# A change to a kernel

A Trainium2 kernel in raw Bass. Each change is traced through the code before it is run; then its result is given, and at the end why.

## The inputs

From the reference program:

~~~python
D_MODEL = 1024
BATCH = 1
SEQ = 1024
DEPTH = 1
DEC_BATCH = 8
DEC_SEQ = 1
PAST_LEN = 4096
PAGE_SIZE = 128
N_GROUPS = 4
W_GRP = D_MODEL // N_GROUPS
HEAD_DIM = 64
H_A = W_GRP // HEAD_DIM
H_C = W_GRP // HEAD_DIM
H_M = 4
HEAD_DIM_M = W_GRP // H_M
G_B = 4
GB_DIM = W_GRP // G_B
CHUNK = 128
QBLK = 128
C_PAIRS = ((128, 1), (512, 4), (2048, 16))
C_WIN = 2048
N_MEM = 256
N_BUCKETS = 32
MAX_DIST = 2048
CONV_W = 3
D_FF = ((8 * D_MODEL // 3 + 127) // 128) * 128
FORGET_BIAS_MEAN = 2.0
EPS = 1e-6
NEG = -1e30
PROJ_WIDTHS = (W_GRP, W_GRP, W_GRP, H_A, W_GRP, W_GRP, W_GRP, W_GRP, W_GRP, W_GRP)
D_IN = sum(PROJ_WIDTHS)
kernel_name = 'hybrid_fox_sgu_dilated_mem_decoder_step'
_drawn_inputs = setup_inputs
def setup_inputs(seed: int = 0) -> dict:
    key = jax.random.key(seed)
    ks = iter(jax.random.split(key, 40))
    def nrm(shape, scale=1.0):
        return scale * jax.random.normal(next(ks), shape, jnp.float32)
    n_pages = PAST_LEN // PAGE_SIZE
    n_used = DEC_BATCH * n_pages
    n_pool = n_used + (n_used + 3) // 4
    cw = min(C_WIN, PAST_LEN)
    page_table = jax.random.permutation(next(ks), n_pool)[:n_used].reshape(DEC_BATCH, n_pages).astype(jnp.int32)
    return {
        'x_prompt': nrm((BATCH, SEQ, D_MODEL)),
        'x_sample': nrm((DEC_BATCH, DEC_SEQ, D_MODEL)),
        'mem_prompt': nrm((BATCH, N_MEM, D_MODEL)),
        'cache_a_k': nrm((DEPTH, n_pool, PAGE_SIZE, H_A, HEAD_DIM)),
        'cache_a_v': nrm((DEPTH, n_pool, PAGE_SIZE, H_A, HEAD_DIM)),
        'cache_a_logf': jax.nn.log_sigmoid(FORGET_BIAS_MEAN + nrm((DEPTH, n_pool, PAGE_SIZE, H_A))),
        'cache_c_k': nrm((DEPTH, DEC_BATCH, cw, H_C, HEAD_DIM)),
        'cache_c_v': nrm((DEPTH, DEC_BATCH, cw, H_C, HEAD_DIM)),
        'cache_mem_k': nrm((DEPTH, DEC_BATCH, N_MEM, H_M, HEAD_DIM_M)),
        'cache_mem_v': nrm((DEPTH, DEC_BATCH, N_MEM, H_M, HEAD_DIM_M)),
        'state_ffn_conv': nrm((DEPTH, DEC_BATCH, CONV_W - 1, 2 * D_FF)),
        'page_table': page_table,
        'norm_mix': 1.0 + nrm((DEPTH, D_MODEL), 0.02),
        'w_in': nrm((DEPTH, D_MODEL, D_IN), D_MODEL ** -0.5),
        'b_forget': FORGET_BIAS_MEAN + nrm((DEPTH, H_A), 0.5),
        'qk_gain': 1.0 + nrm((DEPTH, 6, HEAD_DIM), 0.02),
        'w_spatial': nrm((DEPTH, G_B, CHUNK, CHUNK), CHUNK ** -0.5),
        'b_spatial': 1.0 + nrm((DEPTH, G_B, CHUNK), 0.1),
        'rel_bias': nrm((N_BUCKETS, H_C), 0.1),
        'norm_mem': 1.0 + nrm((DEPTH, D_MODEL), 0.02),
        'w_mem_kv': nrm((DEPTH, D_MODEL, 2 * W_GRP), D_MODEL ** -0.5),
        'norm_out': 1.0 + nrm((DEPTH, D_MODEL), 0.02),
        'w_out': nrm((DEPTH, D_MODEL, D_MODEL), D_MODEL ** -0.5),
        'norm_ffn': 1.0 + nrm((DEPTH, D_MODEL), 0.02),
        'w_up': nrm((DEPTH, D_MODEL, 2 * D_FF), D_MODEL ** -0.5),
        'conv_w': nrm((DEPTH, CONV_W, 2 * D_FF), CONV_W ** -0.5),
        'conv_b': nrm((DEPTH, 2 * D_FF), 0.02),
        'w_down': nrm((DEPTH, D_FF, D_MODEL), D_FF ** -0.5),
    }
def setup_inputs(seed=0):
    import zlib
    import numpy as np
    out = dict(_drawn_inputs(seed))
    spreads = {}
    factors = {'norm_mix': 2.825,
     'norm_mem': 2.837,
     'norm_out': 3.573,
     'norm_ffn': 2.936,
     'conv_b': 5.106}
    for name, (base, spread) in spreads.items():
        noise = np.random.default_rng([zlib.crc32(name.encode()), seed]).standard_normal(out[name].shape)
        drawn = base * np.exp(spread * noise) if base else spread * noise
        out[name] = jnp.asarray(drawn.astype(out[name].dtype))
    for name, factor in factors.items():
        out[name] = (out[name] * factor).astype(out[name].dtype)
    return out
~~~

## The kernel

This version passes the check below. Parts that the changes do not touch are left out, as marked.

~~~python
import math
import numpy as np
import concourse.bass as bass
from concourse import mybir
from concourse.alu_op_type import AluOpType as ALU
from contextlib import ExitStack
P = 128
DM, SEQ, NSAMP, NMEM = 1024, 1024, 8, 256
COLS = NSAMP + SEQ
KC = DM // P
NT = SEQ // P
WG, HD, NH = 256, 64, 4
# ... lines 13 to 15 left out
PAGES, PSZ, NPOOL = 32, 128, 320
# ... lines 17 to 21 left out
BLK = [(0, 512), (512, 260), (772, 512), (1284, 512), (1796, 512)]
ATT, DIL, MEMG = 0, 1, 2
# ... lines 24 to 72 left out
def build(nc, t):
# ... lines 74 to 78 left out
    with ctx:
# ... lines 80 to 125 left out
        NW = 12
        whi, o = at("whi", [P, NW, 512], f32r, o); wlo, o = at("wlo", [P, NW, 512], f32r, o)
        wst, o = at("wst", [P, 4, 512], f32, o)
# ... lines 129 to 147 left out
        vst, o2 = at("vst", [P, 2, NT, 2 * HD + 2], f32, o2)
# ... lines 149 to 186 left out
        XP = {0: 0, 3: 1, 4: 2, 1: 3, 5: 4, 6: 5, 2: 6, 7: 7}
# ... lines 188 to 265 left out
        def S(name):
            if name not in sems:
                sems[name] = ctx.enter_context(nc.semaphore(name))
            return sems[name]
        units = [(5, 0), (5, 1)] + [(b, tt) for b in range(5) for tt in ["S"] + list(range(NT))]
        UI = {k: i for i, k in enumerate(units)}
        NU = len(units)
        prompt_no = {}
        for k in units:
            if k[1] != "S":
                prompt_no[k] = len(prompt_no)
        bank = {k: (6 if k[1] == "S" else (prompt_no[k] + 2 * (k[0] in (2, 3, 4))) % 4) for k in units}
        WID = [w for _, w in BLK] + [512]
        NORM = {0: (0, 8, 0), 3: (0, 8, 2), 4: (256, 4, 4), 5: (0, 4, 5)}
        COPY = {1: (0, 256), 4: (0, 256), 5: (256, 256)}
        norm_units = [k for k in units if k[0] in NORM]
        NI = {k: i for i, k in enumerate(norm_units)}
# ... lines 283 to 288 stand in the diff
            return NSAMP if k[1] == "S" else P
        def xwhere(i):
            c0, w = ((516, NMEM), (0, 516), (516, 516))[i // 8]
# ... lines 292 to 298 left out
        POS = {5: 0, 0: 1, 1: 2, 2: 3, 3: 4, 4: 5}
        WAT = [WID[b] for b in (5, 0, 1, 2, 3, 4)]
        def prev_in_bank(k):
            same = [m for m in units[:UI[k]] if bank[m] == bank[k]]
# ... lines 303 to 305 left out
        def zdst(k):
# ... lines 307 to 309 left out
            return zo[:, prompt_no[k] % 4, :]
        def chunk_turns():
            turns = {u: [] for u in range(-1, NU)}
            for b in range(1, 5):
                for kc in range(KC):
                    turns[UI[(b - 1, kc if kc < 4 else 7)]].append(POS[b] * KC + kc)
            return turns
        CT = chunk_turns()
        CT_load = {u: [q + 4 for q in CT[u] if q + 4 < 6 * KC] for u in range(NU)}
        n_out = {0: 2, 1: 1, 2: 1, 3: 2, 4: 2, 5: 2}
        NKP = 48
        k_room = {u: 0.0 for u in range(NU)}
        for u_, (b_, t_) in enumerate(units):
# ... lines 323 to 325 left out
        K_AT = {u: [] for u in range(NU)}
        acc_, n_ = 0.0, 0
        for u_ in range(NU):
            acc_ += k_room[u_]
            while n_ < NKP and acc_ * NKP >= (n_ + 1) * sum(k_room.values()) * 0.999:
                K_AT[u_].append(n_)
                n_ += 1
        assert n_ == NKP
        BIAS_PART = {units[units.index((0, 5)) + 1 + q]: q for q in range(4)}
        K_ASK = {u: [n + 4 for n in K_AT.get(u - 1, ()) if n + 4 < NKP] for u in range(NU)}
        NKA = NSAMP * PAGES // 4
# ... lines 337 to 339 left out
        o_ka = t["o_ka"]; o_va = t["o_va"]; o_kc = t["o_kc"]; o_vc = t["o_vc"]; o_mk = t["o_mk"]; o_mv = t["o_mv"]
        def load_pages(sp, pool, seq, group, slot, pages=range(4), dst=ring, sem="ring_ld"):
# ... lines 342 to 354 left out
        CROWS = [128, 96, 96]
        cm = [(DIL, c, b0) for b0 in (0, 4) for c in range(3)] + [(MEMG, c, b0) for b0 in (0, 4) for c in range(2)]
        NCM = len(cm)
        def cm_load(sp, dst, i, sem, key):
            g, c, b0 = cm[i]
            if g == DIL:
                src = ck_rows(t["cache_c_" + key], c, b0)
                n = CROWS[c]
            else:
                src = t["cache_mem_" + key][0, b0:b0 + 4, c * P:(c + 1) * P].rearrange("b r h e -> r b (h e)")
                n = P
            sp.dma_start(dst[0:n], src).then_inc(sem, 16)
        HEADS = [(ATT, hh) for hh in range(NH)] + [(MEMG, 0), (MEMG, 2)] + [(DIL, hh) for hh in range(NH)]
        PAIR = [0, 0, 1, 1, 2, 3, 4, 4, 5, 5]
        PAIR_GROUP = [ATT, ATT, MEMG, MEMG, DIL, DIL]
        STEPS = len(HEADS) * NT
# ... lines 371 to 377 left out
        p_no = {x: n + 1 for n, x in enumerate(PROD)}
# ... lines 379 to 385 left out
        g_end = {d: max(n for n in range(NG) if d in GRAN[n][0]) for d in range(KC)}
        XT = [7, 6, 5, 4, 3, 2, 1, 0, "S"]
        SX = {0: 0, 2: 1, 3: 2, 1: 3}
# ... lines 389 to 395 stand in the diff
            return HEADS[H][0] != MEMG
        def prep_piece(H, s):
            if H + 1 >= len(HEADS):
# ... lines 399 to 404 left out
        def qtile(g):
            H, s = divmod(g, NT)
            return s if not two(H) else ALTERNATE_0[s] if H == 0 else ALTERNATE[s] if H + 1 < len(HEADS) else NT - 1 - s
        big_to = [0]
        for g_ in range(STEPS):
            big_to.append(big_to[-1] + (nblk(g_) > 4))
        FIRST = {"k0": 4, "k1": 5, "q1": 6, "q0": 7}
        prep_list = [(H, p) for H in range(len(HEADS)) for p in ((PREP_TWO if two(H) else PREP_MEM).values() if H else FIRST)]
        PN = {k: i + 1 for i, k in enumerate(prep_list)}
        def pbank(H, piece):
            return FIRST[piece] if H == 0 else 7 if (H, piece) == (1, "k0") else 3
        NVA = NSAMP * PAGES // 4
        NV = NVA + NCM
        def vset(k):
            if k < NVA:
                return k // 8, k % 8 == 0, k % 8 == 7
            i = k - NVA
# ... lines 422 to 428 stand in the diff
            [C0 + (k - VM) * 25 // (NV - VM) for k in range(VM, NV)]
        for k_ in range(32, NVA):
            v_step[k_] = max(v_step[k_], M0 + 6)
        V_AT = {}
        for k_, g_ in enumerate(v_step):
            V_AT.setdefault(g_, []).append(k_)
        def v_total(k):
            return 16 * (k // 4 + 1)
        def k_total(n):
            return 64 * (n // 4 + 1) if n < NKA else 64 * (NKA // 4) + 16 * ((n - NKA) // 4 + 1)
        SET_END = {}
# ... lines 440 to 449 stand in the diff
        def _(sp):
            sp.dma_start(prm_a[:, :], t["prm"][:, 0:PR["gain"][1]]).then_inc(S("prm_ld"), 16)
            def w_load(q):
                b, kc = divmod(q, KC)
                b -= 1
                src = t["w_in"][0, kc * P:(kc + 1) * P, BLK[b][0]:BLK[b][0] + WID[b]] if b >= 0 else \
# ... lines 456 to 458 left out
                sp.dma_start(wst[:, q % 4, 0:WID[b]], src).then_inc(S(f"stage_ld{q % 4}"), 16)
# ... lines 460 to 476 left out
            def outputs(k):
                b, tt = k
                n = prompt_no[k]
                z = zo[:, n % 4, :]
                r = slice(tt * P, (tt + 1) * P)
                so = S(f"zo_out{n % 4}")
                if b == 2:
                    sp.wait_ge(S("ob_ready"), tt + 1)
                    sp.dma_start(scr_b[r, :], ob[:, tt % 2, :]).then_inc(S(f"ob_out{tt % 2}"), 16)
                    return
                if b in NORM:
                    sp.wait_ge(S("zo_dve"), NI[k] + 1)
                if b in COPY:
                    sp.wait_ge(S("act_z"), UI[k] + 1)
# ... lines 491 to 496 stand in the diff
                grp, par = PAIR_GROUP[hp], hp % 2
                nk = 2 if grp == MEMG else NT
                qd, kd = (qst0, kst0) if hp == 0 else (qst[:, par], kst[:, par])
                sp.dma_start(qd[:, :, :], pair(scr_q[grp], hp % 2)).then_inc(S(f"qk_ld{par}"), 16)
                sp.dma_start(kd[:, 0:nk, :], pair((o_ka, o_kc, o_mk)[grp], hp % 2)).then_inc(S(f"qk_ld{par}"), 16)
            def toe_load(dst, row, sem):
                r = row + 3 if row else 0
                src = scr_r[r:r + 1, 0:SEQ]
                sp.dma_start(dst, bass.AP(src.tensor, src.offset, [[1, P], [1, SEQ]])).then_inc(S(sem), 16)
            def k_load(n):
                sp.wait_ge(S("k_used"), n - 3)
                if n < NKA:
                    load_pages(sp, kpool, n // 8, n % 8, n % 4)
                else:
                    cm_load(sp, ring[:, n % 4], n - NKA, S(f"ring_ld{n % 4}"), "k")
            for u, k in enumerate(units):
# ... lines 513 to 515 left out
                if k == (0, 5):
# ... lines 517 to 519 left out
                    for s4 in range(4):
                        load_pages(sp, kpool, 0, s4, s4)
                if k == (2, 2):
                    for s4 in range(4):
                        uses = [m for m in prompt_no if prompt_no[m] % 4 == s4 and m[0] in (0, 5)]
                        sp.wait_ge(S(f"zo_out{s4}"), 16 * sum(n_out[m[0]] for m in uses))
                    sp.wait_ge(S("lft_pe"), 10)
                    qk_load(0)
                if u >= 2 and units[u - 2][1] != "S" and units[u - 2][0] != 2:
                    outputs(units[u - 2])
                if u >= 4 and units[u - 4][1] != "S" and units[u - 4][0] == 2:
                    outputs(units[u - 4])
# ... lines 532 to 540 left out
                if k == (4, 1):
                    sp.wait_ge(S("w_split"), 6 * KC)
                    sp.wait_ge(S("rdram"), 32)
# ... lines 544 to 549 stand in the diff
                        for i, part in enumerate(parts):
# ... lines 551 to 576 stand in the diff
                    sp.dma_start(scr_qs[2], zs[:, BLK[4][0] + WG:BLK[4][0] + 2 * WG]).then_inc(S("qs_dram"), 16)
                    sp.dma_start(t["o_zs"], zs[:, :]).then_inc(S("out"), 16)
                if g == 4:
                    v_load(1)
# ... lines 581 to 588 left out
                if s == 0 and H in (2, 3, 4, 6):
                    sp.wait_ge(S("p_tp"), PN[{2: (1, "q0"), 3: (3, "q0"), 4: (4, "q1"), 6: (5, "q1")}[H]])
                    qk_load({2: 2, 3: 3, 4: 4, 6: 5}[H])
                if s == 3 and H in (2, 4, 5, 6):
                    sp.wait_ge(S("s_pv"), 8 * H)
                    v_load({2: 2, 4: 3, 5: 4, 6: 5}[H])
                if g == 33:
                    sp.wait_ge(S("k_used"), NKA)
                    sp.wait_ge(S("qb_ld"), 32)
                    sp.dma_start(qb[:, :, :], bass.AP(scr_qs.tensor, scr_qs[2].offset, [[0, P], [1, 8 * WG]])).then_inc(S("qb_ld"), 16)
                if g - 2 in CMK_AT and CMK_AT[g - 2] + 4 < NCM:
                    k_load(NKA + 4 + CMK_AT[g - 2])
# ... lines 601 to 612 left out
            sp.wait_ge(S("k_used"), NKA + NCM)
# ... lines 614 to 636 left out
            sp.wait_ge(S("s_pv"), STEPS)
# ... lines 638 to 680 left out
            def down_load(n):
# ... lines 682 to 685 left out
                src = dnL[fa_:fb_, :, dd[0] * P:dd[0] * P + w].rearrange("f p c -> p f c")
                dst = dnr[n % 2][:, 0:(fb_ - fa_) * w].rearrange("p (f c) -> p f c", c=w)
                sp.dma_start(dst, src).then_inc(S(f"wgt_ld{n % 2}"), 16)
# ... lines 689 to 736 left out
            def wait(self, name, c):
                if c > self.cur.get(name, 0):
                    self.cur[name] = c
                    self.eng.wait_ge(S(name), c)
        def zview(k):
            return ps[0:rows(k), bank[k], :]
        def wait_zo_free(e, k):
            n = prompt_no[k]
            if n >= 4:
# ... lines 746 to 749 left out
                if done:
                    e.wait_ge(S(f"zo_out{n % 4}"), 16 * done)
# ... lines 752 to 761 left out
        def U3(par):
            return ps[:, 3 * par:3 * par + 3, 0:CH]
# ... lines 764 to 766 left out
        def _(pe):
# ... lines 768 to 772 left out
            for c in range(3):
                n = CROWS[c]
                o_ = NR + sum(CROWS[:c])
# ... lines 776 to 806 left out
            def sgu(tt):
# ... lines 808 to 814 left out
                v = zo[:, prompt_no[k] % 4, WG:2 * WG]
# ... lines 816 to 820 left out
            def prep(H, piece):
                hp, i = PAIR[H], int(piece[1])
                src = (qst if piece[0] == "q" else kst)[:, hp % 2]
                bank_ = pbank(H, piece)
                if hp == 0:
                    src = qst0 if piece[0] == "q" else kst0
                T_.wait(f"qk_ld{hp % 2}", 32 * (hp // 2 + 1))
                if (H, piece) == (1, "k1"):
                    T_.wait("act_z", NU)
                elif H > 0:
                    T_.wait("p_lo", PN[(H, piece)] - 1)
                nb = 2 if piece == "k0" and not two(H) else 4
                for j in range(nb):
                    m = pe.transpose(ps[:, bank_, j * P:(j + 1) * P], src[:, 4 * i + j, :], ident)
# ... lines 835 to 838 left out
            def qk(g):
                H, s = divmod(g, NT)
                W = P * nblk(g)
# ... lines 842 to 848 stand in the diff
                if s == 1 and two(H):
                    T_.wait("p_lo", PN[(H, "q0")])
                if s == 4 and not two(H):
                    T_.wait("p_lo", PN[(H, "q1")])
                if s == 0:
                    T_.wait("p_lo", PN[(H, "q1" if two(H) else "q0")])
                    if HEADS[H][0] == ATT:
                        T_.wait(f"c_ld{H % 2}", 16 * (H // 2 + 1))
                        T_.wait("q_ones", 1 if H == 0 else 3)
                    else:
                        T_.wait("q_ones", H % 2 + 4)
                slot_free(g)
                if g in (48, 60):
                    T_.wait("gmax", 3 if g == 48 else 4)
                if g == 58:
                    T_.wait("mx", 4)
                p, bank_ = H % 2, 2 * (g % 2)
                if two(H):
                    q0 = qtile(g) * P
                    for c in range(0, W, 512):
                        w = min(512, W - c)
                        out = ps[:, bank_ + c // 512, 0:w]
                        pe.matmul(out, qhl[:, p, q0:q0 + P], khh[:, p, c:c + w], start=True, stop=False)
                        i = pe.matmul(out, q1c[0:HD + 2, p, q0:q0 + P], klc[:, p, c:c + w], start=False, stop=True)
                else:
                    q_ = qhl if s < 4 else q1c
                    for a in range(2):
                        q0, c = a * 512 + (s % 4) * P, a * NMEM
                        out = ps[:, bank_, c:c + NMEM]
                        pe.matmul(out, q_[:, p, q0:q0 + P], khh[:, p, c:c + NMEM], start=True, stop=False)
                        i = pe.matmul(out, q_[0:HD + 2, p, q0:q0 + P], klc[:, p, c:c + NMEM], start=False, stop=True)
                i.then_inc(S("s_qk"), 1)
            CUT_KC = 5
            for u, k in enumerate(units):
                b, tt = k
                pk = prev_in_bank(k)
                if k == units[NU - 1]:
# ... lines 886 to 898 left out
                for kc in range(KC):
                    if tt == "S" or (b == 5 and tt == 0):
                        pe.wait_ge(S("w_split"), POS[b] * KC + kc + 1)
                    if b == 0:
# ... lines 903 to 909 stand in the diff
                    pe.matmul(out, lh, whi[:, sl, 0:w], start=(kc == 0), stop=False)
                    pe.matmul(out, lh, wlo[:, sl, 0:w], start=False, stop=False)
                    i = pe.matmul(out, ll, whi[:, sl, 0:w], start=False, stop=(kc == KC - 1))
                    if tt == NT - 1 or (b == 5 and tt == 1):
                        i.then_inc(S("w_used"), 1)
                    elif kc == KC - 1:
# ... lines 916 to 921 stand in the diff
                if k == (5, 0):
                    stats(0)
                if k == (0, "S"):
# ... lines 925 to 955 left out
                        i = pe.transpose(ps[:, 5, (j - 4) * P:(j - 3) * P], lg[:, g % 2, j * P:(j + 1) * P], ident)
                    i.then_inc(S("s_tpb"), 1)
            def pv_(g):
# ... lines 959 to 965 stand in the diff
                for j in range(nb):
                    if two(H):
                        i = pe.matmul(ps[:, 6, 0:HD + 1], pts[:, g % 2, j, :], vst[:, hp % 2, j, VCOL[H % 2]],
                                      start=(j == 0), stop=(j == nb - 1))
                    else:
                        a, m = divmod(j, 2)
                        i = pe.matmul(ps[:, 6, a * (HD + 1):(a + 1) * (HD + 1)], pts[:, g % 2, j, :], vst[:, hp % 2, m, VCOL[a]],
                                      start=(m == 0), stop=(m == 1))
                i.then_inc(S("s_pv"), 1)
            def v_sum(k):
                n, first, final = vset(k)
                T_.wait("dve_set", 7)
# ... lines 978 to 981 left out
                for q in range(4):
                    if k < NVA:
                        e_, v = sA[:, k // 8, 4 * (k % 8) + q, :], vring[:, k % 4, q, :]
                    else:
                        grp, c, b0 = cm[k - NVA]
                        nk = CROWS[c] if grp == DIL else P
                        e_, v = (sC if grp == DIL else sM)[0:nk, c, b0 + q, :], vring[0:nk, k % 4, q, :]
                    m = pe.matmul(ps[32 * q:32 * q + NH, 7, 0:WG], e_, v, start=first, stop=final)
                m.then_inc(S("v_used"), 1)
            def turn(x):
                tt = XT[x]
                T_.wait("o_scaled", x + 1)
                if x < 2:
                    T_.wait("s_nm", STEPS - 1 + x)
                if x == 2:
                    T_.wait("den_cp", 1)
                    T_.wait("s_o", STEPS)
                if x == 4:
                    T_.wait("s_eva", STEPS)
# ... lines 1001 to 1003 left out
                for j in range(KC):
                    src = oS[:, j // 2, (j % 2) * P:(j % 2 + 1) * P] if tt == "S" else oN[:, tt, j * P:(j + 1) * P]
                    m = pe.transpose(OBANK(x, r)[:, j // 4, j % 4, :], src, ident[0:r, 0:r])
                m.then_inc(S("ot_pe"), 1)
            for g in range(STEPS + 3):
                if 0 <= g - 2 < STEPS:
                    tp(g - 2)
                H, s = divmod(g, NT)
# ... lines 1012 to 1018 stand in the diff
                mine = V_AT.get(g, ())
                late = [k for k in mine if any(vset(n)[1] for n in mine if n <= k)]
# ... lines 1021 to 1023 left out
                if g == STEPS - 6:
# ... lines 1025 to 1031 left out
                if 0 <= g - 3 < STEPS:
# ... lines 1033 to 1035 left out
                if g in TURN_MAX:
                    i = TURN_MAX[g]
                    grp, a, b, bank_, c0 = GMAX[i]
                    T_.wait("pm", i + 1)
                    T_.wait("s_nm", g)
                    pe.transpose(ps[0:b - a, bank_, c0:c0 + P], small[:, grp, a:b], ident).then_inc(S("mx_pe"), 1)
                if g in SEND_MAX:
                    i = SEND_MAX[g]
                    grp, a, b, bank_, c0 = GMAX[i]
# ... lines 1045 to 1048 left out
                if STEPS - 1 <= g < STEPS + 1:
                    turn(g - STEPS + 1)
            def product(par, lhs_hi, lhs_lo, rhs_hi, rhs_lo, nk, before=None):
                for n in range(nk):
# ... lines 1053 to 1056 left out
                    for ch in range(3):
                        out = ps[:, 3 * par + ch, 0:CH]
# ... lines 1059 to 1061 left out
                        i = pe.matmul(out, lhs_lo(kc), rhs_hi(kc)[:, cs], start=False, stop=(n == nk - 1))
# ... lines 1063 to 1073 left out
            pe.wait_ge(S("s_exp"), STEPS)
# ... lines 1075 to 1172 left out
            for n, (dd, fa_, fb_) in enumerate(GRAN):
# ... lines 1174 to 1191 left out
        def _(act):
            def split_hi(q):
                w = WAT[q // KC]
# ... lines 1195 to 1201 stand in the diff
                if i >= 2 * KC:
                    act.wait_ge(S("w_used"), kc + 1)
                act.activation(hhi[:, kc, c], xslot(i), ACT.Copy, scale=gain[:, g, kc:kc + 1]).then_inc(S("x_hi"), 1)
# ... lines 1205 to 1228 left out
            act.wait_ge(S("dve_set"), 1)
            act.wait_ge(S("const_ld"), 96)
            def second_half():
                for i in range(2 * KC, 3 * KC):
                    x_hi(i)
                    x_square(i)
                    if i in (19, 20):
                        act.wait_ge(S("lft_pe"), 4 * (i - 18))
                        act.activation(lft[:, i - 19].rearrange("p h c -> p (h c)"), ps[:, 4 + i - 19, :], ACT.Copy)\
                            .then_inc(S("lft_cp"), 1)
                act.wait_ge(S("lsuf"), 1)
            def bias_copies():
                act.wait_ge(S("rdram"), 32)
                for i in range(2):
                    act.wait_ge(S("lft_pe"), 8 + i + 1)
                    for b4 in range(4):
                        v = ps[:, 4 + i, :].rearrange("p (h b g q) -> p b q g h", h=NH, b=4, q=4)[:, b4]
                        m = act.activation(bias_k[:, :, 8 * (4 * i + b4):8 * (4 * i + b4) + 8, :], v, ACT.Copy)
# ... lines 1247 to 1252 left out
            def evict(u, k):
# ... lines 1254 to 1262 left out
                act.wait_ge(S("z_done"), u + 1)
# ... lines 1264 to 1269 left out
                if b in COPY:
# ... lines 1271 to 1273 left out
                    m = act.activation(dst[:, c0:c0 + w], z[:, c0:c0 + w], ACT.Copy, scale=rx)
                if b == 2:
                    m = act.activation(dst[:, 0:512], z[:, :], ACT.Gelu_apprx_tanh, scale=rx)
                if b in NORM:
# ... lines 1278 to 1280 left out
                    if u == NU - 1:
                        act.activation(dst[:, c0:c0 + nh * HD], z[:, c0:c0 + nh * HD], ACT.Copy, scale=rx)
# ... lines 1283 to 1296 left out
                if k == (2, 4):
                    act.wait_ge(S("csum_pe"), 2)
                    act.activation(crow[:, 0, :], ps[0:32, 7, 64:64 + P], ACT.Copy).then_inc(S("crow"), 1)
                    act.activation(crow[:, 2, :], ones[0:32, :], ACT.Copy, scale=0.0).then_inc(S("crow"), 1)
# ... lines 1301 to 1305 left out
            def first_hi(piece):
                T_.wait("p_tp", PN[(0, piece)])
# ... lines 1308 to 1316 left out
            def tail_copy(i, piece):
                T_.wait("p_lo", PN[(0, piece)])
                act.activation(cut_tails[:, i, :], ps[0:HD, FIRST[piece], FREE - 512:512], ACT.Copy).then_inc(S("tail_cp"), 1)
            def tail_hi():
                T_.wait("tail_cp", 2)
                act.activation(khh[HD:P, 0, FREE:SEQ], cut_tails[:, 0, :], ACT.Copy)
                act.activation(khh[0:HD, 0, FREE:SEQ], cut_tails[:, 0, :], ACT.Copy)
                act.activation(qhl[0:HD, 0, FREE:SEQ], cut_tails[:, 1, :], ACT.Copy, scale=gcol(0, 0))
                act.activation(q1c[0:HD, 0, FREE:SEQ], cut_tails[:, 1, :], ACT.Copy, scale=gcol(0, 0)).then_inc(S("tail_hi"), 1)
            def hi(H, piece):
                T_.wait("p_tp", PN[(H, piece)])
                i, p = int(piece[1]), H % 2
                if not two(H):
                    for a in range(2):
                        r0 = a * HD
                        if piece[0] == "q":
                            m = act.activation((q1c if i else qhl)[0:HD, p, a * 512:(a + 1) * 512], ps[r0:r0 + HD, 3, 0:512], ACT.Copy,
                                               scale=gcol(H, r0))
                        else:
                            c, z = slice(a * NMEM, (a + 1) * NMEM), ps[r0:r0 + HD, 3, 0:NMEM]
                            act.activation(khh[HD:P, p, c], z, ACT.Copy)
                            m = act.activation(khh[0:HD, p, c], z, ACT.Copy)
                    m.then_inc(S("p_hi"), 1)
                    return
                c, r0 = slice(i * 512, i * 512 + 512), p * HD
                if piece[0] == "q":
                    z = ps[r0:r0 + HD, pbank(H, piece), 0:512]
                    act.activation(qhl[0:HD, p, c], z, ACT.Copy, scale=gcol(H, r0))
                    m = act.activation(q1c[0:HD, p, c], z, ACT.Copy, scale=gcol(H, r0))
                else:
                    z = ps[r0:r0 + HD, pbank(H, piece), 0:512]
                    act.activation(khh[HD:P, p, c], z, ACT.Copy)
                    m = act.activation(khh[0:HD, p, c], z, ACT.Copy)
                m.then_inc(S("p_hi"), 1)
            def ex(g):
                W = P * nblk(g)
                T_.wait("s_nm", g + 1)
                if not two(g // NT):
                    T_.wait("s_tpa", g - 1)
                if two(g // NT):
                    m = act.activation(lg[:, g % 2, 0:W], lg[:, g % 2, 0:W], ACT.Exp, scale=-1.0, bias=nm[:, g % 2, 0:1])
                else:
                    for a in range(2):
                        c = slice(a * NMEM, (a + 1) * NMEM)
                        m = act.activation(lg[:, g % 2, c], SBANK(g % 2)[:, c], ACT.Exp, bias=nm[:, g % 2, 1 + a:2 + a])
                m.then_inc(S("s_exp"), 1)
            def eva(g):
# ... lines 1364 to 1366 left out
                act.activation(pts[:, g % 2, 0:nb, :].rearrange("p b c -> p (b c)"), ps[:, 4, 0:nb * P],
                               ACT.Copy).then_inc(S("s_eva"), 1)
            def set_copy(n, k):
                T_.wait("v_used", k + 1)
                for s4 in range(4):
                    T_.wait(f"zo_out{s4}", 16 * sum(n_out[m[0]] for m in prompt_no if prompt_no[m] % 4 == s4 and m[0] != 2))
                act.activation(mkd[:, n, :], ps[:, 7, 0:WG], ACT.Copy).then_inc(S("acc_cp"), 1)
# ... lines 1374 to 1391 left out
            def w_out_hi(d):
# ... lines 1393 to 1395 left out
                act.activation(woh(d), wost(d)[:, :, :], ACT.Copy).then_inc(S("wo_hi"), 1)
            def turn_hi(x):
                r = NSAMP if XT[x] == "S" else P
                act.wait_ge(S("ot_pe"), x + 1)
                act.activation(ocols(hhi, x), OBANK(x, r), ACT.Copy).then_inc(S("o_hi"), 1)
            for piece in FIRST:
                first_hi(piece)
            tail_copy(0, "k1")
# ... lines 1404 to 1413 stand in the diff
                if 0 <= g - 2 < STEPS:
# ... lines 1415 to 1435 stand in the diff
                if g == 50:
                    samp_exp_cm(1, sC)
                    samp_exp_new()
                if g == 61:
                    samp_exp_cm(2, sM)
                if 36 <= g < 52:
                    T_.wait("ob_ld", 16)
                    T_.wait("dve_set", 7)
# ... lines 1444 to 1449 left out
            act.wait_ge(S("s_pv"), STEPS)
# ... lines 1451 to 1470 left out
            def scale_x2(d):
# ... lines 1472 to 1474 left out
                src = x2[:, XP[kc], :]
                act.activation(hgl[:, 0:COLS] if d == KC - 1 else src, src, ACT.Copy, scale=gain[:, 3, kc:kc + 1])\
                    .then_inc(S("hg"), 1)
            def x_high(dst, src):
                act.activation(dst, src, ACT.Copy).then_inc(S("mv_hi"), 1)
            def w_high(p, a, b):
                act.activation(uph[p % 2][:, a:b, :], upr[p % 2][:, a:b, :], ACT.Copy).then_inc(S("st_hi"), 1)
# ... lines 1482 to 1579 left out
            def down_hi(n):
# ... lines 1581 to 1583 left out
                act.activation(dnh[n % 2][:, 0:w], dnr[n % 2][:, 0:w], ACT.Copy).then_inc(S("st_hi"), 1)
# ... lines 1585 to 1626 left out
        def _(dve):
# ... lines 1628 to 1632 left out
            dve.memset(ssx[:, :], 1.0).then_inc(S("dve_set"), 1)
            dve.memset(fa[:, :], 0.0).then_inc(S("dve_set"), 1)
            dve.memset(epsc[:, :], EPS).then_inc(S("dve_set"), 1)
            dve.memset(lmask[:, :], 1.0).then_inc(S("dve_set"), 1)
            dve.wait_ge(S("dve_set"), 4)
            dve.memset(lmask[:, ::PAGES], 0.0).then_inc(S("dve_set"), 1)
# ... lines 1639 to 1656 left out
                    dve.tensor_copy(ssx[:, 11:14], ps[:, 7, 300:303])
                dve.tensor_copy(ssx[:, a:b], ps[:, 7, 288 + a:288 + b]).then_inc(S("st_cp"), 1)
            dve.wait_ge(S("prm_ld"), 16)
# ... lines 1660 to 1666 stand in the diff
                c, w, kc, g = xwhere(i)
                dve.scalar_tensor_tensor(out=hlo[:, kc, c], in0=xslot(i), scalar=gain[:, g, kc:kc + 1],
                                         in1=hhi[:, kc, c].bitcast(f32), op0=ALU.mult, op1=ALU.subtract)\
# ... lines 1670 to 1679 left out
            def second_half():
# ... lines 1681 to 1684 left out
                dve.wait_ge(S("dve_set"), 5)
# ... lines 1686 to 1708 left out
            def reduce_sq(k):
                c0, nh, g0 = NORM[k[0]]
                r, i = rows(k), NI[k]
                dve.wait_ge(S("act_z"), UI[k] + 1)
                if i >= 2:
                    dve.wait_ge(S("rs_norm"), i - 1)
                dve.tensor_reduce(out=ssn[0:r, i % 2, 0:nh], in_=sq[0:r, i % 2, 0:nh * HD].rearrange("p (h e) -> p h e", e=HD),
                                  axis=AX.X, op=ALU.add).then_inc(S("ss_dve"), 1)
            def finish_norm(k):
# ... lines 1718 to 1728 left out
                if k == units[NU - 1]:
# ... lines 1730 to 1745 left out
            def forget(k):
                r = rows(k)
                dve.wait_ge(S("act_z"), UI[k] + 1)
                if k[1] == "S":
                    out = fa[0:r, 32:36]
                    dve.wait_ge(S("dve_set"), 2)
# ... lines 1752 to 1793 left out
            def column_max(i):
                grp, a, b, bank_, c0 = GMAX[i]
# ... lines 1796 to 1798 left out
            def max_copy(i):
                grp, a, b, bank_, c0 = GMAX[i]
                T_.wait("mx_pe", 2 * i + 2)
                dve.tensor_copy(small[:, grp, 64 + a:64 + b], ps[:, bank_, c0 + P:c0 + P + b - a]).then_inc(S("gmax"), 1)
# ... lines 1803 to 1892 left out
            def lo(H, piece):
                T_.wait("p_hi", PN[(H, piece)])
                i, p = int(piece[1]), H % 2
                if not two(H):
# ... lines 1897 to 1906 left out
                    m.then_inc(S("p_lo"), 1)
# ... lines 1908 to 1916 left out
                m.then_inc(S("p_lo"), 1)
            def first_lo(piece):
                T_.wait("p_hi", PN[(0, piece)])
# ... lines 1920 to 1926 left out
                m.then_inc(S("p_lo"), 1)
            def tail_lo():
                T_.wait("tail_hi", 1)
                dve.tensor_tensor(klc[0:HD, 0, FREE:SEQ], cut_tails[:, 0, :], khh[0:HD, 0, FREE:SEQ].bitcast(f32), ALU.subtract)
                dve.scalar_tensor_tensor(out=qhl[HD:P, 0, FREE:SEQ], in0=cut_tails[:, 1, :], scalar=gcol(0, 0),
                                         in1=qhl[0:HD, 0, FREE:SEQ].bitcast(f32), op0=ALU.mult, op1=ALU.subtract)\
                    .then_inc(S("tail_lo"), 1)
            def score(g):
                H, s = divmod(g, NT)
                grp, hh = HEADS[H]
                W = P * nblk(g)
                T_.wait("s_qk", g + 1)
                if two(H):
                    if grp == ATT:
                        T_.wait("toeA_ld", 16)
                        bias_ = toeA[:, 0:W][:, ::-1]
                    else:
                        T_.wait(f"toeC_ld{hh % 2}", 16 * (hh // 2 + 1))
                        bias_ = toeC[:, hh % 2, 0:W][:, ::-1]
                    if g >= 2:
                        T_.wait("s_tpa", g - 1)
                        T_.wait("s_tpb", big_to[g - 1])
                    dve.tensor_tensor_reduce(out=lg[:, g % 2, 0:W], in0=SBANK(g % 2)[:, 0:W], in1=bias_, scale=-1.0,
                                             scalar=3.0e38, op0=ALU.add, op1=ALU.min, accum_out=nm[:, g % 2, 0:1])\
                        .then_inc(S("s_nm"), 1)
                else:
                    T_.wait("s_exp", g - 1)
                    dve.tensor_reduce(out=nm[:, g % 2, 1:3], in_=SBANK(g % 2)[:, 0:W].rearrange("p (a c) -> p a c", a=2), axis=AX.X,
                                      op=ALU.max, negate=True).then_inc(S("s_nm"), 1)
# ... lines 1956 to 1962 left out
            def out(g):
                grp, hh = HEADS[g // NT]
# ... lines 1965 to 1980 left out
            def cm_mul(i):
                grp, c, b0 = cm[i]
                nk = CROWS[c] if grp == DIL else P
                kv = ring[0:nk, i % 4]
                T_.wait("qb_ld", 32 if grp == DIL else 48)
                T_.wait(f"ring_ld{i % 4}", k_total(NKA + i))
                dve.tensor_tensor(kv, kv, (qdil if grp == DIL else qb)[0:nk, b0:b0 + 4, :], ALU.mult).then_inc(S("dve_chain"), 1)
                chain[0] += 1
                multiplied[NKA + i] = chain[0]
            def cm_sum(i):
                grp, c, b0 = cm[i]
                nk = CROWS[c] if grp == DIL else P
                kv = ring[0:nk, i % 4]
                T_.wait("dve_chain", multiplied[NKA + i])
                dst = (sC if grp == DIL else sM)[0:nk, c, b0:b0 + 4, :]
                dve.tensor_reduce(out=dst, in_=kv.rearrange("p b (h e) -> p (b h) e", e=HD), axis=AX.X, op=ALU.add)\
                    .then_inc(S("k_used"), 1)
            def dil_bias():
                T_.wait("k_used", NKA + 6)
                for c in range(3):
                    nk = CROWS[c]
                    m = dve.tensor_tensor(sC[0:nk, c], sC[0:nk, c], bsamp[0:nk, c:c + 1, :].broadcast_to([nk, 8, NH]),
# ... lines 2003 to 2058 left out
            reduce_sq(units[NU - 2])
            new_key(0)
            first_lo("k0")
            finish_norm(units[NU - 3])
            first_lo("k1")
            first_lo("q1")
            finish_norm(units[NU - 2])
            first_lo("q0")
            dve.wait_ge(S("ob_out0"), 64)
# ... lines 2068 to 2076 stand in the diff
            for g in range(STEPS + 3):
# ... lines 2078 to 2093 stand in the diff
                if g in K_STEP:
                    n = K_STEP[g]
                    T_.wait(f"ring_ld{n % 4}", k_total(n))
                    k_mul(n)
                if g - 1 in K_STEP:
                    n = K_STEP[g - 1]
                    T_.wait("dve_chain", multiplied[n])
                    k_sum(n)
                if g >= 3:
                    out(g - 3)
                if g in TURN_MAX:
# ... lines 2105 to 2111 stand in the diff
                    maxima(0, 4, 8)
                if g == 35:
                    subtract_a(1)
# ... lines 2115 to 2123 left out
                if g == 56:
                    T_.wait("k_used", NKA + NCM)
# ... lines 2126 to 2143 left out
                if g == STEPS - 3:
# ... lines 2145 to 2150 left out
                if g == STEPS - 2:
                    for x in range(2):
                        scale_last(x)
                if STEPS < g:
                    turn_lo(g - STEPS - 1)
            for x in range(2, 5):
                scale_last(x)
            dve.wait_ge(S("s_nm"), STEPS)
            dve.wait_ge(S("s_pv"), STEPS)
# ... lines 2160 to 2178 left out
            def add_x(d):
# ... lines 2180 to 2185 left out
                if d < 2:
                    for ch, cs in enumerate(OPART):
# ... lines 2188 to 2204 left out
            def x_low(dst, src, hi_):
                lows[0] += 1
                dve.wait_ge(S("mv_hi"), lows[0])
                dve.tensor_tensor(dst, src, hi_.bitcast(f32), ALU.subtract).then_inc(S("mv_lo"), 1)
# ... lines 2209 to 2415 left out
        def _(pool):
            pool.memset(nhalf[:, :], -0.5).then_inc(S("pool_chain"), 1)
            chain = [1]
            def inverse_rms(out, src, width, done, value):
                r = src.shape[0]
                n = src.shape[1]
                pool.tensor_scalar(out, src, 1.0 / width, EPS, ALU.mult, ALU.add).then_inc(S("pool_chain"), 1)
# ... lines 2423 to 2447 left out
            def v_load(k):
                if k >= 4:
                    pool.wait_ge(S("v_used"), k - 3)
                if k < NVA:
                    pool.indirect_dma_start(out=vring[:, k % 4].rearrange("p r c -> p (r c)"), out_offset=None, in_=vrows,
                                            in_offset=bass.IndirectOffsetOnAxis(ap=gtab[:, 0, k:k + 1], axis=0))\
                        .then_inc(S(f"vr_ld{k % 4}"), 16)
                else:
                    cm_load(pool, vring[:, k % 4], k - NVA, S(f"vr_ld{k % 4}"), "v")
            for u, k in enumerate(units):
# ... lines 2458 to 2465 left out
                if k == units[NU - 2]:
                    pool.wait_ge(S("rs_norm"), len(norm_units) - 2)
                    pool.wait_ge(S("z_done"), NU - 1)
                    pool.memset(q1c[HD:HD + 2, 0, 0:FREE].bitcast(f32), 1.0).then_inc(S("q_ones"), 1)
                    pool.wait_ge(S("q_ones"), 1)
                if k == units[NU - 1]:
                    pool.wait_ge(S("rs_norm"), len(norm_units) - 1)
                    pool.wait_ge(S("z_done"), NU)
# ... lines 2474 to 2487 left out
            for k in range(4, NV):
# ... lines 2489 to 2494 left out
                if k in (26, 33):
                    par = int(k == 33)
                    pool.wait_ge(S("s_qk"), 8 * (3 + par))
                    pool.memset(klc[HD:HD + 2, par, :].bitcast(f32), 0.0).then_inc(S("q_ones"), 1)
# ... lines 2499 to 2580 left out
~~~

## The check

Each version is built for the chip and then run in the instruction-level simulator with its race detector on. The run must end, and the outputs must be finite and agree with the reference within bounds. A version can fail by a data race, a semaphore race, a deadlock, NaN or inf, wrong values, a read of memory that it has not written, or a refusal by the build. The simulator fills memory that was never written with NaN and refuses most reads of bytes that still belong to an earlier tile.

## Change 1, to the kernel above

~~~diff
--- before.py
+++ after.py
@@ -283,6 +283,8 @@
         dve_units = [k for k in units if k[0] in NORM or k[0] == 1]
         DI = {k: i for i, k in enumerate(dve_units)}
         first_kg = UI[(1, 0)]
+        def wslot(q):
+            return (q + 8) % NW
         def xi(k):
             return 9 + k[1] if k[0] == 5 else (0 if k[1] == "S" else 1 + k[1])
         def rows(k):
@@ -389,7 +391,7 @@
         qdil = oN[:, :, WG:2 * WG]
         OCOL = {ATT: 0, DIL: WG, MEMG: 3 * WG}
         ALTERNATE = [7, 0, 6, 1, 5, 2, 4, 3]
-        ALTERNATE_0 = [6, 0, 7, 1, 5, 2, 4, 3]
+        ALTERNATE_0 = [6, 0, 5, 1, 7, 2, 4, 3]
         PREP_TWO = {0: "k0", 2: "k1", 4: "q1", 6: "q0"}
         PREP_MEM = {0: "k0", 3: "q0", 6: "q1"}
         def two(H):
@@ -422,7 +424,7 @@
             ends = (3, 6, 8, 10)
             n = next(x for x in range(4) if i < ends[x])
             return 8 + n, i in (0, 3, 6, 8), i + 1 == ends[n]
-        V0 = 6
+        V0 = 8
         VA, VM = 4 * NT - V0, 40
         M0, C0 = 4 * NT, 6 * NT
         v_step = [V0 + k for k in range(VA)] + [M0 + (k - VA) * 16 // (VM - VA) for k in range(VA, VM)] + \
@@ -440,10 +442,10 @@
         for k_ in range(NV):
             if vset(k_)[2]:
                 SET_END[v_step[k_]] = SET_END.get(v_step[k_], []) + [(vset(k_)[0], k_)]
-        K_STEP = {1 + 2 * i: NKP + i for i in range(NKA - NKP)}
+        K_STEP = {g_: NKP + i for i, g_ in enumerate(sorted([16] + list(range(3, 32, 2))))}
         GMAX = [(0, 0, 16, 7, 256), (0, 16, 32, 1, 0), (1, 0, 32, 1, 0), (2, 0, 32, 1, 0)]
-        TURN_MAX = {3: 0, 33: 1, 46: 2, 57: 3}
-        SEND_MAX = {4: 0, 34: 1, 47: 2, 59: 3}
+        TURN_MAX = {5: 0, 33: 1, 46: 2, 57: 3}
+        SEND_MAX = {6: 0, 34: 1, 47: 2, 59: 3}
         CMK_AT = {33 + 2 * i + (2 if i >= 6 else 0): i for i in range(NCM)}
         block = ctx.enter_context(nc.Block())
         @block.sync
@@ -491,6 +493,12 @@
                 dst = {0: (scr_q[0], o_ka), 1: (o_va,), 3: (scr_q[1], o_kc), 4: (o_vc, scr_q[2]), 5: (o_mk, o_mv)}[b]
                 for i, d in enumerate(dst):
                     sp.dma_start(d[r, :], z[:, i * WG:(i + 1) * WG]).then_inc(so, 16)
+            def v_load(hp):
+                grp, par = PAIR_GROUP[hp], hp % 2
+                nk = 2 if grp == MEMG else NT
+                c = (hp % 2) * P
+                src = (o_va, o_vc, o_mv)[grp][:, c:c + 2 * HD].rearrange("(t p) e -> p t e", p=P)
+                sp.dma_start(vst[:, par, 0:nk, 1:1 + 2 * HD], src).then_inc(S(f"v_ld{par}"), 16)
             def pair(x, hp):
                 return x[:, hp * P:(hp + 1) * P].rearrange("(t p) c -> p t c", p=P)
             def qk_load(hp):
@@ -544,6 +552,12 @@
                     toe_load(toeA[:, :], 0, "toeA_ld")
                 if k in ((4, 6), (4, 7)):
                     k_load(NKP + k[1] - 6)
+                if k == (4, 3):
+                    sp.wait_ge(S("w_used"), 5 * KC)
+                    for s4 in range(4):
+                        uses = [m for m in prompt_no if prompt_no[m] % 4 == s4 and m[0] in (0, 1, 5)]
+                        sp.wait_ge(S(f"zo_out{s4}"), 16 * sum(n_out[m[0]] for m in uses))
+                    v_load(0)
                 if k == (3, 0):
                     sp.wait_ge(S("crow"), 3)
                     for half, parts in ((0, (0, 1)), (1, (2, 2))):
@@ -551,26 +565,20 @@
                             sp.dma_start(scr_c[4 * half:4 * half + 4, i].rearrange("h (t p) -> h t p", p=P), crow[:, part, :].bitcast(f32))\
                                 .then_inc(S("crow_dram"), 16)
                     sp.dma_start(t["o_lf"], lf[:, :]).then_inc(S("out"), 16)
-            def v_load(hp):
-                grp, par = PAIR_GROUP[hp], hp % 2
-                nk = 2 if grp == MEMG else NT
-                c = (hp % 2) * P
-                src = (o_va, o_vc, o_mv)[grp][:, c:c + 2 * HD].rearrange("(t p) e -> p t e", p=P)
-                sp.dma_start(vst[:, par, 0:nk, 1:1 + 2 * HD], src).then_inc(S(f"v_ld{par}"), 16)
             def c_rows(H):
                 sp.dma_start(klc[HD:HD + 2, H % 2, :].bitcast(f32), scr_c[H]).then_inc(S(f"c_ld{H % 2}"), 16)
             sp.wait_ge(S("z_done"), NU)
-            v_load(0)
             k_load(NKP + 2)
             c_rows(1)
             qk_load(1)
             outputs(units[NU - 2])
             k_load(NKP + 3)
-            outputs(units[NU - 1])
             for g in range(STEPS):
                 H, s = divmod(g, NT)
                 if g - 2 in K_STEP:
                     k_load(K_STEP[g - 2] + 4)
+                if g == 6:
+                    outputs(units[NU - 1])
                 if g == 10:
                     sp.wait_ge(S("zs_norm"), 3)
                     sp.dma_start(scr_qs[1], zs[:, BLK[3][0]:BLK[3][0] + WG]).then_inc(S("qs_dram"), 16)
@@ -842,7 +850,7 @@
                 if g < 2:
                     T_.wait("act_z", UI[units[NU - 3 + g]] + 1)
                     T_.wait("dve_z", DI[units[NU - 3 + g]] + 1)
-                if g == 2:
+                if g == 4:
                     T_.wait("tail_lo", 1)
                     T_.wait("c_tail", 16)
                     T_.wait("q_ones", 2)
@@ -903,7 +911,7 @@
                         pe.wait_ge(S("x_split"), KC + kc + 1 if tt in ("S", 0, 1, 2) else 2 * KC + kc + 1)
                     if b == 5:
                         pe.wait_ge(S("x_split"), kc + 1)
-                    sl = (POS[b] * KC + kc) % NW
+                    sl = wslot(POS[b] * KC + kc)
                     w = WID[b]
                     lh, ll = hhi[:, kc, c0:c0 + P], hlo[:, kc, c0:c0 + P]
                     out = ps[:, bank[k], 0:w]
@@ -916,6 +924,7 @@
                         i.then_inc(S("z_done"), 1)
                     if k == units[NU - 1] and kc == CUT_KC:
                         qk(0)
+                        qk(1)
                 if tt == NT - 1 or (b == 5 and tt == 1):
                     pe.wait_ge(S("w_used"), (POS[b] + 1) * KC)
                     pe.sem_inc(S("z_done"), 1)
@@ -959,7 +968,7 @@
                 H, s = divmod(g, NT)
                 hp, nb = PAIR[H], nblk(g)
                 T_.wait(f"v_ld{hp % 2}", 16 * (hp // 2 + 1))
-                T_.wait("dve_set", 7)
+                T_.wait("dve_set", 6)
                 T_.wait("s_eva", g + 1)
                 T_.wait("s_evb", big_to[g + 1])
                 T_.wait("s_o", g)
@@ -1012,7 +1021,7 @@
                 piece = prep_piece(H, s)
                 if piece and g not in (0, 2):
                     prep(H + 1, piece)
-                if 0 < g < STEPS:
+                if 1 < g < STEPS:
                     qk(g)
                 if g in (0, 2):
                     prep(1, piece)
@@ -1195,7 +1204,7 @@
                 act.wait_ge(S(f"stage_ld{q % 4}"), 16 * (q // 4 + 1))
                 if q >= NW:
                     act.wait_ge(S("w_used"), q - NW + 1)
-                act.activation(whi[:, q % NW, 0:w], wst[:, q % 4, 0:w], ACT.Copy).then_inc(S("w_hi"), 1)
+                act.activation(whi[:, wslot(q), 0:w], wst[:, q % 4, 0:w], ACT.Copy).then_inc(S("w_hi"), 1)
             def x_hi(i):
                 act.wait_ge(xsem(i), xtotal(i))
                 c, w, kc, g = xwhere(i)
@@ -1404,10 +1413,9 @@
             tail_copy(1, "q1")
             act.activation(fb[:, 0:1], fb[:, 0:1], ACT.Exp)
             ex(0)
-            act.wait_ge(S("z_done"), NU)
+            ex(1)
+            evict(NU - 1, units[NU - 1])
             act.dma_start(klc[HD:HD + 2, 0, FREE:SEQ].bitcast(f32), scr_c[0][:, FREE:SEQ]).then_inc(S("c_tail"), 16)
-            tail_hi()
-            evict(NU - 1, units[NU - 1])
             for g in range(STEPS + 4):
                 for n, k in SET_END.get(g - 1, ()):
                     set_copy(n, k)
@@ -1415,21 +1423,24 @@
                     eva(g - 2)
                 H, s = divmod(g, NT)
                 piece = prep_piece(H, s)
-                if piece and g:
+                if piece and g > 2:
                     hi(H + 1, piece)
+                if g == 3:
+                    hi(1, "k1")
                 if g >= STEPS - 4:
                     T_.wait("s_o", g - 3)
                     o_square(1, qtile(g - 4))
-                if 0 < g < STEPS:
+                if 1 < g < STEPS:
                     ex(g)
-                if g == 1:
+                if g == 2:
+                    tail_hi()
                     hi(1, "k0")
                 if g == 73:
                     T_.wait("s_nm", 9 * NT)
                     w_out_hi(0)
                 if STEPS <= g < STEPS + 2:
                     turn_hi(g - STEPS)
-                if g == 5:
+                if g == 7:
                     samp_exp(0)
                 if g == 36:
                     samp_exp(1)
@@ -1660,7 +1671,7 @@
             def split_lo(q):
                 dve.wait_ge(S("w_hi"), q + 1)
                 w = WAT[q // KC]
-                dve.tensor_tensor(wlo[:, q % NW, 0:w], wst[:, q % 4, 0:w], whi[:, q % NW, 0:w].bitcast(f32),
+                dve.tensor_tensor(wlo[:, wslot(q), 0:w], wst[:, q % 4, 0:w], whi[:, wslot(q), 0:w].bitcast(f32),
                                   ALU.subtract).then_inc(S("w_split"), 1)
             def x_lo(i):
                 dve.wait_ge(S("x_hi"), i + 1)
@@ -2068,9 +2079,9 @@
             dve.wait_ge(S("ob_out1"), 64)
             dve.wait_ge(S("crow_dram"), 64)
             score(0)
+            score(1)
             forget_bias(0)
-            tail_lo()
-            reduce_sq(units[NU - 1])
+            dve.wait_ge(S("z_done"), NU)
             dve.memset(vst.rearrange("p a t e -> p (a t) e")[:, :, 0:2 * HD + 2:2 * HD + 1], 1.0).then_inc(S("dve_set"), 1)
             dve.memset(sso[:, :], 1.0)
             dve.memset(sC[:, :, :, :], NEG)
@@ -2078,16 +2089,18 @@
                 H, s = divmod(g, NT)
                 if 0 <= g - 2 < STEPS:
                     evb(g - 2)
-                if 0 < g < STEPS:
+                if 1 < g < STEPS:
                     score(g)
                 piece = prep_piece(*divmod(g - 1, NT)) if g > 1 else None
                 if g == 2:
+                    tail_lo()
                     lo(1, "k0")
-                    dve.wait_ge(S("p_lo"), PN[(1, "k0")])
+                if g == 4:
+                    reduce_sq(units[NU - 1])
                     dve.memset(ps[:, 7, 0:WG], 0.0).then_inc(S("dve_set"), 1)
                     dve.wait_ge(S("dve_set"), 7)
                     maxima(0, 0, 4)
-                if g == 4:
+                if g == 6:
                     finish_norm(units[NU - 1])
                 if piece:
                     lo((g - 1) // NT + 1, piece)
@@ -2105,7 +2118,7 @@
                     column_max(TURN_MAX[g])
                 if g in SEND_MAX:
                     max_copy(SEND_MAX[g])
-                if g == 4:
+                if g == 6:
                     subtract_a(0)
                 if g == 32:
                     forget_bias(1)
~~~

### Trace

1. Hunks in order.
   - New `wslot(q)` rotates the 12 slots of `whi`/`wlo`; used by PE, ACT and DVE.
   - `ALTERNATE_0` moves query tile 7 from s=2 to s=4.
   - `V0` 6→8 moves `v_sum` steps.
   - `K_STEP` becomes 3,5,…,15,16,17,…,31. `TURN_MAX`/`SEND_MAX` entry 0 moves to 5/6.
   - SP: `v_load` is defined earlier; `v_load(0)` moves to unit (4,3) with new waits; `outputs(units[NU-1])` moves to g=6.
   - PE: tail waits move to g==4, `qk(1)` goes inside the last unit, `pv_` waits `dve_set` 6.
   - ACT: `ex(1)` and `evict(NU-1)` come early, `tail_hi` and `hi(1,"k0")` at g=2, `hi(1,"k1")` at g=3, `samp_exp(0)` at 7.
   - DVE: `score(1)` early, a `z_done` wait, `tail_lo` at g=2, `reduce_sq` and the bank 7 memset at g=4, `finish_norm` and `subtract_a(0)` at g=6.

2. Weight slots. Do all users agree? Matmul, `split_lo` and the ACT split all index `wslot`. Reuse distance is still 12, and `w_used >= q-NW+1` frees q-12, which has the same slot. Last block q=40..47 takes (48..55)%12 = 0..7; slots 8..11 hold q=36..39, freed at `w_used` 40.

3. `v_load(0)` at (4,3). It waits `w_used` 5*KC = 40, so slots 8..11 are dead. SP had already waited `w_split` 48 at (4,1), so `wst` is dead. Its source `o_va` comes from block 1. The four `zo_out` waits sum blocks 5, 0, 1. Could block 3 outputs fill the count? Their slots are refilled only after `wait_zo_free` saw the earlier outputs complete, so the counts are causally met. The address of `vst` (`o2`) is left out; it matters and stays unseen.

4. Ones columns. The memset writes columns 0 and 129, the DMA columns 1..128: disjoint. `dve_set` increments: ssx, fa, epsc, lmask, lmask zero = 5, vst = 6, bank 7 = 7. `pv_` needs the vst one, so 6 is right; `v_sum` keeps 7.

5. `qk(1)` in the last unit. Prompt numbers: (4,5)=39, (4,6)=40, (4,7)=41, giving banks 1, 2, 3. `qk(0)`: tile 6, W=896, banks 0 and 1. `qk(1)`: tile 0, W=128, bank 2 only. The open accumulation in bank 3 is untouched. Bank 2 is released by `act_z` and `dve_z` of units[NU-2]. Waits: `p_lo` 4 comes from `first_lo("q0")`, which stands before `score(0)` and waits only ACT's fourth `first_hi`. DVE's `finish_norm(units[NU-2])` before it needs Pool's norm; Pool waits `rs_norm` len-1 before `z_done` NU, so that norm does not need the last unit. No cycle.

6. Tile 7. Tiles at g=0..3 are 6, 0, 5, 1, with columns below 896. `tail_hi`/`tail_lo` write only FREE:SEQ. If FREE is 896, as `ps[..., FREE-512:512]` beside the last tile suggests, these are disjoint. Tile 7 runs at g=4 with waits `tail_lo`, `c_tail`, `q_ones` 2. The removed ACT `z_done` wait is replaced by `act.wait_ge(S("z_done"), u + 1)` in `evict`, before the tail DMA and `tail_hi`.

7. Does g=4 close a cycle? `reduce_sq(units[NU-1])` now follows `score(4)`, which needs `q_ones` 2. If Pool awaited the last `ss_dve` before that memset, it would hang. Pool's increment is in omitted lines after its `z_done` NU wait. At NU-2 the printed form is waits, then memset, and `rs_norm` len-2 there shows that unit's norm follows. The last unit has the same opening, but its order is not printed.

8. `prep(1, …)` chain. ACT: `ex(2)`, `tail_hi`, `hi(1,"k0")` at g=2, then `hi(1,"k1")` before `ex(3)`. PE issues k0 at g=0 and k1 at g=2, the latter after `act_z` NU. DVE takes `lo` k0 at 2 and k1 at 3. `p_hi` and `p_lo` go 5, 6 in list order. PE at g=4 waits `p_lo` 6 from DVE g=3, whose `out(0)` needs only `pv_(0)` at PE g=3. It proceeds.

9. Removed wait `p_lo` PN[(1,"k0")] before the bank 7 memset. Is `lo(1,"k0")`'s PSUM read finished? PE's `prep(1,"q1")` waits `p_lo` 6 before `qk(4)`; `score(4)` waits `s_qk` 5 and precedes the memset. The path closes it.

10. Maxima. `maxima(0, 0, 4)` at 4 gives `pm`; PE transposes into bank 7 after `pm` 1, hence after the memset. The second transpose and `max_copy` are at 6, then `subtract_a(0)`, `samp_exp(0)` at 7, `v_sum(0)` at 8. The spacing follows the data order.

11. `K_STEP`: 1+15 = 16 entries, n=48..63, ends at 31. `k_load(52)` at SP g=5 awaits `k_used` 49, made by `k_sum(48)` at DVE g=4. At 15, 16, 17 each sum follows the next mul, on different ring slots. `outputs(units[NU-1])` at SP g=6 needs DVE g=6, whose k loads were issued already.

12. `V0`=8: VA=24, k=0..23 at 8..31, k=24..39 at 32..47; k=32 is at 40, after `samp_exp(1)` at 36. Pool's k=26 memset (`q_ones` 4) must precede `qk(32)`: even with `v_load(26)` first it needs `v_used` 23, v_sum(22) at g=30. For k=33, `v_used` 30 arrives at g=37, before `qk(40)`. No deadlock there.

13. Memsets of `vst`, `sso`, `sC` formerly followed `reduce_sq`'s `act_z` NU wait; now only `z_done` NU. That matters only if they overlay `sq`, `zo` or inputs of the last `evict`. Likewise `lg[:, 1]` is now written before `z_done` NU. Placement lines are left out, so no conflict is shown.

14. Weighing: every printed wait chain closes. The riskiest new access is `v_load(0)` into `vst` while the last block multiplies, closed by `sp.wait_ge(S("w_used"), 5 * KC)` with slots 0..7 in use. Remaining doubt is about overlays (a data race) and Pool's order. The forecast is a pass.

Verdict before the run: it passes the check (chance of passing: 70 in 100).

### Result

The version passed the check.

## Why change 1 passed

A near version deadlocked:

~~~text
DeadlockException: Deadlock detected!
simulate(): machine quiescent with 8 timeline(s) still parked — deadlock:
  Core 0: PE waits for DVE, DVE waits for PE.
  Core 0: PE is stuck at I-4970 (EventSemaphore, just before kernel.py:977): dve_set (Sem199) is 6 and must be >= 7. DVE I-17169 (Memset, kernel.py:2100) would add 1, but comes 8 instructions after I-17158, where DVE is stuck.
  Core 0: DVE is stuck at I-17158 (Reciprocal, kernel.py:1980): s_pv (Sem150) is 0 and must be >= 1. PE I-4977 (Matmult, kernel.py:977) would add 1, but comes 7 instructions after I-4970, where PE is stuck; 79 more instructions would add to it.
[cut]
~~~

From that version to this one:

~~~diff
--- before.py
+++ after.py
@@ -969,5 +969,5 @@
                 hp, nb = PAIR[H], nblk(g)
                 T_.wait(f"v_ld{hp % 2}", 16 * (hp // 2 + 1))
-                T_.wait("dve_set", 7)
+                T_.wait("dve_set", 6)
                 T_.wait("s_eva", g + 1)
                 T_.wait("s_evb", big_to[g + 1])
~~~

The place that could most easily have broken is the pair `pv_` / `out`. In the loop, `out(g - 3)` makes DVE wait at g=3 for `s_pv` 1, which PE gives in `pv_(0)`. The change moves the bank 7 memset, the seventh `dve_set` increment, from DVE's `g == 2` to `g == 4`, behind that wait.

The line that keeps it right is `T_.wait("dve_set", 6)` in `pv_`. Five increments come from the setup memsets. The sixth is the `vst` ones memset, placed before the loop, so it needs nothing from `pv_`. `pv_` reads `vst` and writes bank 6, so it needs the sixth and not the bank 7 zeroing. `v_sum`, which uses bank 7, keeps 7.

The near version differs only in that number. Its message shows PE at I-4970 with `dve_set` 6 and needing 7, the Memset I-17169 that would add 1 lying 8 instructions after DVE's stuck Reciprocal I-17158, and that Reciprocal waiting for `s_pv` 1. In the kernel before the change, 7 was safe because the memset stood at `g == 2`, before `out(0)`.

The rule comes from the code and the message: a wait must not require an increment that its engine issues only after waiting for something that the waiter issues behind that wait.

On a chip. No chip run of this version is shown, and a pass in the simulator leaves that open.

The trace in hindsight. Step 4 decided it: "`pv_` needs the vst one, so 6 is right", with the count 5, then 6, then 7, which the message's value 6 confirms. Step 8 adds that `out(0)` needs `pv_(0)` at PE g=3. The trace never joined the two to say that a wait for 7 would close a cycle. One detail of step 11 is false: only the sums for 15 and 16 follow the next mul (at g=16 and g=17), while the sum for 17 comes at g=18, before the next mul at g=19. This harms nothing. The pass settles, for the simulator, the doubts in steps 3, 7 and 13 about the address of `vst`, Pool's order at the last unit, and overlays. Those steps rested on left-out lines, and step 6 assumed FREE is 896.

To carry over. When a memset that increments a counted semaphore is moved later in one engine's loop, recount every wait on that semaphore, and check that no waiter must finish before that engine can reach the moved increment.
